# A change to a kernel

A Trainium2 kernel in Tile for eight cores. Each change is traced through the code before it is run; then its result is given, and at the end why.

## The inputs

From the reference program:

~~~python
D_MODEL = 1024
BATCH = 1
SEQ = 256
DEPTH = 2
GRID_W = 64
CTX_LEN = 256
N_MOD = 9
D_FF = 2816
NA_HEADS = 8
NA_HEAD_DIM = 64
NA_WIDTH = NA_HEADS * NA_HEAD_DIM
NA_KH = 8
NA_KW = 16
POOL_WINDOWS = (2, 4, 8, 16)
POOL_GROUPS = len(POOL_WINDOWS)
POOL_WIDTH = D_MODEL - NA_WIDTH
POOL_GROUP_DIM = POOL_WIDTH // POOL_GROUPS
EVEN_IN_WIDTH = 3 * NA_WIDTH + POOL_WIDTH
EVEN_MIX_WIDTH = NA_WIDTH + POOL_WIDTH
CONV_WIDTH = D_MODEL
CONV_K = 3
N_EVEN = (DEPTH + 1) // 2
N_ODD = DEPTH // 2
RMS_EPS = 1e-6
NEG_INF = -1e30
kernel_name = "hybrid_natten_pool_shortconv_dit"
_drawn_inputs = setup_float32
def setup_float32(seed: int = 0) -> dict:
    key = jax.random.key(0)
    ks = jax.random.split(key, 18)
    D = D_MODEL
    def nrm(k, shape, s):
        return jax.random.normal(k, shape, jnp.float32) * s
    return {
        "x": nrm(ks[0], (BATCH, SEQ, D), 1.0),
        "c": nrm(ks[1], (BATCH, D), 1.0),
        "ctx": nrm(ks[2], (BATCH, CTX_LEN, D), 1.0),
        "c_ctx": nrm(ks[3], (D,), 1.0),
        "mod_w": nrm(ks[4], (DEPTH, D, N_MOD * D), 0.5 * D ** -0.5),
        "mod_b": nrm(ks[5], (DEPTH, N_MOD * D), 0.01),
        "norm_g": 1.0 + nrm(ks[6], (DEPTH, 3, D), 0.02),
        "ffn_w13": nrm(ks[7], (DEPTH, 2, D, 2 * D_FF), D ** -0.5),
        "ffn_w2": nrm(ks[8], (DEPTH, 2, D_FF, D), D_FF ** -0.5),
        "even_w_in": nrm(ks[9], (N_EVEN, D, EVEN_IN_WIDTH), D ** -0.5),
        "even_w_out": nrm(ks[10], (N_EVEN, EVEN_MIX_WIDTH, D), EVEN_MIX_WIDTH ** -0.5),
        "na_rpb": nrm(ks[11], (N_EVEN, NA_HEADS, 2 * NA_KH - 1, 2 * NA_KW - 1), 0.1),
        "pool_w": nrm(ks[12], (N_EVEN, POOL_GROUPS, POOL_GROUP_DIM, POOL_GROUP_DIM), POOL_GROUP_DIM ** -0.5),
        "pool_scale": 1.0 + nrm(ks[13], (N_EVEN, POOL_WIDTH), 0.1),
        "conv_w_in": nrm(ks[14], (N_ODD, D, 3 * CONV_WIDTH), D ** -0.5),
        "conv_w": nrm(ks[15], (N_ODD, CONV_K, CONV_WIDTH), CONV_K ** -0.5),
        "conv_w_out": nrm(ks[16], (N_ODD, CONV_WIDTH, D), CONV_WIDTH ** -0.5),
        "final_g": 1.0 + nrm(ks[17], (D,), 0.02),
    }
def setup_float32(seed=0):
    import zlib
    import numpy as np
    out = dict(_drawn_inputs(seed))
    spreads = {}
    factors = {'mod_b': 3.06, 'norm_g': 3.816, 'na_rpb': 8.0, 'final_g': 2.892}
    for name, (base, spread) in spreads.items():
        noise = np.random.default_rng([zlib.crc32(name.encode()), seed]).standard_normal(out[name].shape)
        drawn = base * np.exp(spread * noise) if base else spread * noise
        out[name] = jnp.asarray(drawn.astype(out[name].dtype))
    for name, factor in factors.items():
        out[name] = (out[name] * factor).astype(out[name].dtype)
    return out
def setup_inputs():
    return {k: jnp.asarray(v).astype(jnp.bfloat16) for k, v in setup_float32(0).items()}
~~~

## The kernel

This version passes the check below. Parts that the changes do not touch are left out, as marked.

~~~python
import numpy as np
import ml_dtypes
from concourse import bass, mybir
BF = mybir.dt.bfloat16
F32 = mybir.dt.float32
FP = mybir.dt.float16
I32 = mybir.dt.int32
ACT = mybir.ActivationFunctionType
ALU = mybir.AluOpType
AX = mybir.AxisListType
ALL = ("core_a", "core_b", "hbm")
EPS = 1e-6
NEG = -1e30
HID = 352
RA, RB, RC = -3.334410949664985, 4.997395048512424, 0.37551865
# ... lines 16 to 25 left out
def _consts():
    ident = np.eye(128, dtype=np.float32)
# ... lines 28 to 46 left out
    epsm = np.zeros((128, 128), np.float32)
    for p in range(4):
        epsm[p] = np.float32(ml_dtypes.bfloat16(left))
        left -= np.float64(epsm[p, 0])
    base = np.concatenate([ident, anti, sel, epsm, mask.reshape(128, 256)], axis=1)
    return base.astype(ml_dtypes.bfloat16), a.astype(ml_dtypes.bfloat16)
def kernel(tc, ins, outs):
    nc = tc.nc
    out = outs[0]
    V, S, G, T, Q = nc.vector, nc.scalar, nc.gpsimd, nc.tensor, nc.sync
    pid = Q.partition_id()
    base_np, pool_np = _consts()
    base_c = nc.inline_tensor(base_np, name="base_const")
    pool_c = nc.inline_tensor(pool_np, name="pool_const")
    scr = nc.dram_tensor("rpb_scratch", [7, 128], BF)
    with (
        tc.sbuf_pool(name="wp", bufs=1) as wp,
        tc.sbuf_pool(name="mwp", bufs=2) as mwp,
        tc.sbuf_pool(name="cm", bufs=1) as cm,
        tc.sbuf_pool(name="wk", bufs=2) as wk,
        tc.psum_pool(name="ps", bufs=1) as pp,
    ):
        rcv = [cm.tile([128, 1024], BF, name=f"rcv{i}") for i in range(8)]
        hnb = [cm.tile([128, 8, 8, 16], FP, name=f"hn{i}") for i in range(10)]
        mdr = [cm.tile([128, 24, 2], F32, name=f"mdr{i}") for i in range(6)]
        fin = [cm.tile([128, 1024], BF, name=f"fin{i}") for i in range(2)]
        shared = [t[:] for t in rcv + hnb + mdr + fin]
# ... lines 74 to 80 stand in the diff
                nsem[0] += 1
                inc = cc.remote_dma_broadcast_einops(dst, src, remote_sem=sem, **kw)
                cc.wait_inc(sem, inc, acquire=[dst])
            def psum(tag, shape, dt=F32):
                return pp.tile(shape, dt, name="ps_" + tag, tag=tag)
            S.preload_act_table(ACT.Silu)
            base = cm.tile([128, 656], BF, name="base")
            S.dma_start(out=base[:], in_=base_c[:])
            rowsA = wk.tile([16, 128], BF, name="rowsA", bufs=1)
# ... lines 90 to 100 stand in the diff
            def load_mw(l, g):
                t = mwp.tile([128, 8, 384], BF, name="mw", tag="mw")
                v = ins["mod_w"][l].rearrange("(k p) n -> p k n", p=128)
                mwt[l, g] = t
                return [Q.dma_start(out=t[:], in_=v[:, :, bass.ds(pid * 384 + 3072 * g, 384)])]
            def after(inst, *loads):
                for load in loads:
                    for d in load():
                        tc.add_manual_dep(
# ... lines 110 to 120 stand in the diff
                v = ins["ffn_w13"][l, i].rearrange("(k p) n -> p k n", p=128)
                u = wp.tile([128, 3, 1024], BF, name=f"w2_{l}{i}")
                w = ins["ffn_w2"][l, i]
                w13t[l, i], w2t[l, i] = t, u
                return (
                    lambda: [Q.dma_start(out=t[:, :, 0:HID], in_=v[:, :, bass.ds(pid * HID, HID)])],
                    lambda: [Q.dma_start(out=t[:, :, HID:2 * HID], in_=v[:, :, bass.ds(pid * HID + 2816, HID)])],
                    lambda: [Q.dma_start(out=u[:, 0:2, :], in_=w[0:256].rearrange("(j p) n -> p j n", p=128)),
                             Q.dma_start(out=u[0:96, 2, :], in_=w[256:352])],
                )
            ldf = {(l, i): load_ffn(l, i) for l in range(2) for i in range(2)}
            ev = ins["even_w_in"][0].rearrange("(k p) n -> p k n", p=128)
            wkq = wp.tile([128, 8, 128], BF, name="wkq")
            wvu = wp.tile([128, 8, 128], BF, name="wvu")
            wcomb = wp.tile([128, 1024], BF, name="wcomb")
            wop = wp.tile([128, 1024], BF, name="wop")
            pq = Q.snap(pid // 2)
            pmat = wp.tile([128, 2, 256], BF, name="pmat")
            pw = wp.tile([64, 128], BF, name="pw")
            def load_kq():
                return [Q.dma_start(out=wkq[:, :, 0:64], in_=ev[:, :, bass.ds(pid * 64 + 512, 64)]),
                        Q.dma_start(out=wkq[:, :, 64:128], in_=ev[:, :, bass.ds(pid * 64, 64)])]
            def load_vu():
                return [Q.dma_start(out=wvu[:, :, 0:64], in_=ev[:, :, bass.ds(pid * 64 + 1024, 64)]),
                        Q.dma_start(out=wvu[:, :, 64:128], in_=ev[:, :, bass.ds(pid * 64 + 1536, 64)])]
            def load_eout():
                return [
                    Q.dma_start(out=pw[:], in_=ins["pool_w"][0, 0]),
                    Q.dma_start(out=wop[:], in_=ins["even_w_out"][0, bass.ds(pq * 128 + 512, 128), :]),
                    Q.dma_start(out=wcomb[0:64, :], in_=ins["even_w_out"][0, bass.ds(pid * 64, 64), :]),
                    Q.dma_start(out=pmat[:],
                                in_=pool_c[bass.ds(pq, 1), :, :].rearrange("o (j p) n -> p (o j) n", p=128)),
# ... lines 153 to 156 left out
            def load_cv(j):
                return lambda: [Q.dma_start(out=wcv[:, :, j, :], in_=cv[:, :, bass.ds(pid * 128 + 1024 * j, 128)])]
            def load_wco():
                return [Q.dma_start(out=wco[:], in_=ins["conv_w_out"][0])]
            ones = cm.tile([128, 128], BF, name="ones")
            V.memset(ones[:], 1.0 / 1024.0)
            one1 = cm.tile([128, 64], BF, name="one1")
# ... lines 164 to 167 left out
            S.activation(scf[:].rearrange("p k s -> p s k"), pA[:].rearrange("p (s k) -> p s k", s=2), ACT.Silu)
            sc = cm.tile([128, 8, 2, 2], BF, name="sc")
            V.tensor_copy(sc[:, :, 0, :], scf[:])
            V.tensor_tensor(sc[:, :, 1, :], scf[:], sc[:, :, 0, :], ALU.subtract)
            md = {}
            def warm(n):
                w = psum("w", [128, 512])
                for _ in range(n):
                    T.matmul(w[:], lhsT=ident, rhs=base[:, 0:512], start=True, stop=True)
            def mods(l, g):
                t = mwt[l, g]
                pm = psum("m", [128, 3, 2, 2])
                for j in range(3):
                    for k in range(8):
                        T.matmul(pm[:, j], lhsT=t[:, k, j * 128:(j + 1) * 128], rhs=sc[:, k],
                                 start=k == 0, stop=k == 7)
                pay = wk.tile([128, 3, 2], F32, name="mpay", tag="mpay")
                r = V.tensor_reduce(pay[:], pm[:].rearrange("p j h s -> p j s h"), AX.X, ALU.add)
                i = l * 3 + g
                bcast(mdr[i][:], pay[:], repeat="R p j s -> S p (R j) s")
                return r
            def mods_in(l, g):
                i = l * 3 + g
                m = cm.tile([128, 24, 2], F32, name=f"md{i}")
                bsrc = (colB if l == 0 else colC)[:, 24 * g:24 * g + 24]
                V.tensor_tensor(m[:], mdr[i][:], bsrc.unsqueeze(2).to_broadcast([128, 24, 2]), ALU.add)
                n = 2 if (l == 0 and g < 2) else 1
                gs = cm.tile([128, 2, 8], F32, name=f"gs{i}")
                for s in range(n):
                    V.scalar_tensor_tensor(gs[:, s, :], m[:, 8:16, s], 1.0, gcol(l, g), ALU.add, ALU.mult)
                gt = cm.tile([128, 2, 8], F32, name=f"gt{i}")
                for s in range(n):
                    V.tensor_scalar(gt[:, s, :], m[:, 16:24, s], 1.0 if g == 1 else 0.5, None, ALU.mult)
# ... lines 201 to 216 stand in the diff
            nr = [0]
            def a2a(ysb):
                i = nr[0] % 8
                nr[0] += 1
# ... lines 221 to 243 stand in the diff
                    return rstd(self.st, 16)
                def norm(self, shift):
                    r = self.rnorm()
                    xr = wk.tile([128, 8, 16], F32, name="xr", tag="xr")
                    V.tensor_tensor(xr[:], self.xg[:], r[:].unsqueeze(1).to_broadcast([128, 8, 16]), ALU.mult)
                    self.z = wk.tile([128, 8, 16], FP, name="z", tag="z", bufs=4)
                    return V.tensor_tensor(self.z[:], xr[:], bk(shift), ALU.add)
                def send(self):
                    return send_hn(self.z[:])
            def send_hn(z):
                i = nh[0] % 10
                nh[0] += 1
                bcast(hnb[i][:], z, repeat="R p k t -> S p R k t")
                return hnb[i]
            def evict_y(y0, y1):
                ysb = wk.tile([128, 1024], BF, name="ysb", tag="ysb", bufs=3)
                S.copy(ysb[:, 0:512], y0[:])
                e = V.tensor_copy(ysb[:, 512:1024], y1[:])
                return e, a2a(ysb[:])
            def ffn(hn, l, i, fill):
                w13, w2 = w13t[l, i], w2t[l, i]
                def at(n):
                    for f in fill.get(n, ()):
                        f()
                hs = []
                for m in range(3):
                    mp = MW[m]
                    ps = psum(f"ab{m}", [128, 2, 128])
                    for ab in range(2):
                        for k in range(8):
                            T.matmul(ps[0:mp, ab, :], lhsT=w13[:, k, ab * HID + m * 128:ab * HID + m * 128 + mp],
                                     rhs=hn[:, :, k, :], start=k == 0, stop=k == 7)
                        if ab == 0:
                            at(2 * m)
                    sa = wk.tile([128, 128], F32, name="sa", tag=f"sa{m}")
                    si = S.activation(sa[0:mp, :], ps[0:mp, 0, :], ACT.Silu)
                    if m == 0 and "early" in fill:
                        after(si, *fill["early"])
                    h = wk.tile([128, 128], BF, name="h", tag=f"h{m}")
                    V.tensor_tensor(h[0:mp, :], sa[0:mp, :], ps[0:mp, 1, :], ALU.mult)
                    hs.append(h)
                    at(2 * m + 1)
                ysb = wk.tile([128, 1024], BF, name="ysb", tag="ysb", bufs=3)
                for n in range(2):
                    y = psum(f"y{n}", [128, 512])
                    for m in range(3):
# ... lines 290 to 298 stand in the diff
            pX = psum("y0", [128, 8, 64], BF)
            for k in range(8):
                T.transpose(pX[:, k, :], xin[:, k * 128:(k + 1) * 128], ident[0:64, 0:64])
            xr4 = cm.tile([128, 4, 8, 16], F32, name="xr4")
# ... lines 303 to 343 stand in the diff
                V.tensor_tensor(xg[:], xn4[:, c4], bk(gs[:, s, :]), ALU.mult)
                z = wk.tile([128, 8, 16], FP, name="z", tag="z", bufs=4)
                zi = V.tensor_tensor(z[:], xg[:], bk(m[:, 0:8, s]), ALU.add)
# ... lines 347 to 407 stand in the diff
            def proj_vu(c, tag):
                ps = psum(tag, [128, 128])
                n = 128 if c < 2 else 64
# ... lines 411 to 417 stand in the diff
                T.transpose(pv[:, 0:n], vut[c][0:n], identh[0:n, 0:n])
# ... lines 419 to 456 stand in the diff
                V.reduce_max(nm[:], sps[i][:], AX.X, negate=True)
                pe = wk.tile([128, 512], FP, name="pe", tag="pe")
# ... lines 459 to 515 stand in the diff
            V.memset(zp[:, 0:1], 0.0)
            V.memset(zp[:, 257:258], 0.0)
            pj = [psum(f"ab{j}", [128, 2, 128]) for j in range(3)]
            cgs = cm.tile([128, 2, 128], F32, name="cgs")
            tap = lambda j: colC[:, 72 + j:73 + j]
            cb = [cm.tile([128, 128], F32, name=f"cb{c}") for c in range(2)]
            def conv_in(c, js):
                for j in js:
                    for k in range(8):
                        T.matmul(pj[j][:, c, :], lhsT=wcv[:, k, j, :], rhs=hn[c][:, :, k, :],
                                 start=k == 0, stop=k == 7)
            def conv_z(c):
                S.copy(cgs[:, c], pj[1][:, c])
                V.tensor_tensor(zp[:, 1 + 128 * c:129 + 128 * c], cgs[:, c], pj[2][:, c], ALU.mult)
            def conv_ab(c):
                a = wk.tile([128, 128], F32, name="ca", tag="ca")
                V.tensor_scalar(a[:], zp[:, 128 * c:128 * c + 128], tap(0), None, ALU.mult)
                V.scalar_tensor_tensor(cb[c][:], zp[:, 128 * c + 1:128 * c + 129], tap(1), a[:], ALU.mult, ALU.add)
            def conv_out(c):
                d = wk.tile([128, 128], F32, name="cd", tag="cd")
                V.scalar_tensor_tensor(d[:], zp[:, 128 * c + 2:128 * c + 130], tap(2), cb[c][:], ALU.mult, ALU.add)
                e = wk.tile([128, 128], BF, name="ce", tag="ce")
                V.tensor_tensor(e[:], d[:], pj[0][:, c], ALU.mult)
                ys = []
                for n in range(2):
                    y = psum(f"y{n}", [128, 512])
                    T.matmul(y[:], lhsT=e[:], rhs=wco[:, n * 512:(n + 1) * 512], start=True, stop=True)
                    ys.append(y)
                return evict_y(*ys)
            conv_in(0, (1, 2, 0))
            conv_z(0)
            conv_ab(0)
            mods(1, 2)
            conv_in(1, (1, 2))
            conv_z(1)
            conv_in(1, (0,))
            for c in range(2):
                e, rc = conv_out(c)
# ... lines 554 to 577 stand in the diff
                Q.dma_start(out=out[0, 128 * c:128 * c + 128, :], in_=fin[c][:])
            pays = [None, None]
            def final0():
# ... lines 581 to 588 stand in the diff
~~~

## The check

Each version is built for the chip and then run in the instruction-level simulator with its race detector on. The run must end, and the outputs must be finite and agree with the reference within bounds. A version can fail by a data race, a semaphore race, a deadlock, NaN or inf, wrong values, a read of memory that it has not written, or a refusal by the build. The simulator fills memory that was never written with NaN and refuses most reads of bytes that still belong to an earlier tile. Tile gives a tile its slot at its first write; tiles of one tag take their slots in the order in which the code first writes them, while other ready work may be reordered; a deadlock over slots is found when the kernel is built. The race detector takes semaphore waits and drains, with what follows from them, as order. Queue order serves between TensorE's matmuls and transposes, except in the row-tile case below; on another engine it does not order a compute instruction's write after an earlier compute instruction's read, whatever the distance. It also counts as data races, when nothing orders them, two engines on one PSUM bank and 32-partition quadrant, reads included; two matmuls from different row tiles of one tiling mode into one bank and quadrant; and two Pool instructions in which different Q7 cores both read or both write the same 16 partitions, the cores being counted from each operand's start partition. A wait on an engine's compute instruction covers its earlier compute instructions. Most reads of SBUF or PSUM bytes last written under another tensor's name are refused, padding included.

## Change 1, to the kernel above

~~~diff
--- before.py
+++ after.py
@@ -74,7 +74,7 @@
         groups = [list(range(8))]
         engines = {mybir.EngineType.PE, mybir.EngineType.DVE, mybir.EngineType.Activation,
                    mybir.EngineType.Pool, mybir.EngineType.SP}
-        with tc.manual_schedule(engines=engines), tc.collective(replica_groups=groups, shared_outs=shared, sems=38) as cc:
+        with tc.manual_schedule(engines=engines), tc.collective(replica_groups=groups, shared_outs=shared, sems=39) as cc:
             nsem = [0]
             def bcast(dst, src, **kw):
                 sem = cc.sems[nsem[0]]
@@ -90,11 +90,13 @@
             Q.dma_start(out=rowsA[0:8, :], in_=ins["c"][0].rearrange("(k p) -> k p", p=128))
             Q.dma_start(out=rowsA[8:16, :], in_=ins["c_ctx"][:].rearrange("(k p) -> k p", p=128))
             xin = wk.tile([64, 1024], BF, name="xin", bufs=1)
-            xpid = S.partition_id()
             for c4 in range(4):
-                src, eng, r = (ins["x"], S, xpid) if c4 < 2 else (ins["ctx"], Q, pid)
-                eng.dma_start(out=xin[16 * c4:16 * c4 + 16, :],
-                              in_=src[0, bass.ds(r * 16 + 128 * (c4 % 2), 16), :])
+                src = ins["x"] if c4 < 2 else ins["ctx"]
+                Q.dma_start(out=xin[16 * c4:16 * c4 + 16, :],
+                            in_=src[0, bass.ds(pid * 16 + 128 * (c4 % 2), 16), :])
+            rowsB = wk.tile([120, 128], BF, name="rowsB", bufs=1)
+            S.dma_start(out=rowsB[0:72, :], in_=ins["mod_b"][0].rearrange("(k p) -> k p", p=128))
+            S.dma_start(out=rowsB[72:120, :], in_=ins["norm_g"].rearrange("l g (k p) -> (l g k) p", p=128))
             ident, anti, sel = base[:, 0:128], base[:, 128:256], base[:, 256:272]
             epsm, maskc = base[:, 272:400], base[:, 400:656]
             mwt = {}
@@ -110,11 +112,9 @@
                             d.ins, inst.ins.name,
                             mybir.DependencyInfo(mybir.DependencyClass.Sync, mybir.DependencyReason.DATA),
                             reason="load window")
-            load_mw(0, 0)
-            rowsB = wk.tile([128, 128], BF, name="rowsB", bufs=1)
-            S.dma_start(out=rowsB[0:72, :], in_=ins["mod_b"][0].rearrange("(k p) -> k p", p=128))
-            S.dma_start(out=rowsB[72:120, :], in_=ins["norm_g"].rearrange("l g (k p) -> (l g k) p", p=128))
-            S.dma_start(out=rowsB[120:128, :], in_=ins["final_g"][:].rearrange("(k p) -> k p", p=128))
+            mw00 = mwp.tile([128, 8, 384], BF, name="mw", tag="mw")
+            mv = ins["mod_w"][0].rearrange("(k p) n -> p k n", p=128)
+            Q.dma_start(out=mw00[:, :, 0:256], in_=mv[:, :, bass.ds(pid * 256, 256)])
             w13t, w2t = {}, {}
             def load_ffn(l, i):
                 t = wp.tile([128, 8, 2 * HID], BF, name=f"w13_{l}{i}")
@@ -201,16 +201,16 @@
                 md[l, g] = (gs, m, gt)
             def bk(ap):
                 return ap.unsqueeze(2).to_broadcast([128, 8, 16])
-            def rstd(v, n):
-                y = wk.tile([128, n], F32, name="ny", tag=f"ny{n}")
+            def rstd(v, n, P=128):
+                y = wk.tile([P, n], F32, name="ny", tag=f"ny{n}")
                 V.tensor_scalar(y[:].bitcast(I32), v.bitcast(I32), -0.5, 1597463007.0, ALU.mult, ALU.add)
-                a = wk.tile([128, n], F32, name="na", tag=f"na{n}")
+                a = wk.tile([P, n], F32, name="na", tag=f"na{n}")
                 V.tensor_tensor(a[:], y[:], y[:], ALU.mult)
-                h = wk.tile([128, n], F32, name="nb", tag=f"nb{n}")
+                h = wk.tile([P, n], F32, name="nb", tag=f"nb{n}")
                 V.tensor_tensor(h[:], a[:], v, ALU.mult)
-                q = wk.tile([128, n], F32, name="nq", tag=f"nq{n}")
+                q = wk.tile([P, n], F32, name="nq", tag=f"nq{n}")
                 V.scalar_tensor_tensor(q[:], h[:], RA, h[:], ALU.add, ALU.mult)
-                r = wk.tile([128, n], F32, name="nr", tag=f"nr{n}")
+                r = wk.tile([P, n], F32, name="nr", tag=f"nr{n}")
                 V.scalar_tensor_tensor(r[:], q[:], RB, y[:], ALU.add, ALU.mult)
                 return r
             nh = [0]
@@ -221,23 +221,25 @@
                 bcast(rcv[i][:], ysb, rearrange="R (S t) d -> S (R t) d")
                 return rcv[i]
             class Chain:
-                def __init__(self, rc, x_old, gate, name):
-                    self.rc, self.x_old, self.gate, self.name = rc, x_old, gate, name
-                def res(self, gcols):
-                    ss = psum("s", [128, 256])
+                def __init__(self, rc, x_old, gate, name, tag):
+                    self.rc, self.x_old, self.gate, self.name, self.tag = rc, x_old, gate, name, tag
+                def res(self, norm=True):
+                    ss = psum(self.tag, [128, 256])
                     ps, self.st = ss[:, 0:128].rearrange("p (k t) -> p k t", k=8), ss[:, 128:144]
                     for k in range(8):
                         T.matmul(ps[:, k, :], lhsT=self.rc[:, k * 128:(k + 1) * 128], rhs=sel, start=True, stop=True)
-                    T.matmul(self.st, lhsT=epsm, rhs=one1[:, 0:16], start=True, stop=False)
+                    if norm:
+                        T.matmul(self.st, lhsT=epsm, rhs=one1[:, 0:16], start=True, stop=False)
                     t1 = wk.tile([128, 8, 16], F32, name="t1", tag="t1")
                     V.tensor_tensor(t1[:], ps, bk(self.gate), ALU.mult)
                     xn = cm.tile([128, 8, 16], F32, name=self.name)
                     V.tensor_tensor(xn[:], t1[:], self.x_old, ALU.add)
                     sq = wk.tile([128, 8, 16], BF, name="sq", tag="sq")
                     S.activation(sq[:], xn[:], ACT.Square)
-                    xg = wk.tile([128, 8, 16], F32, name="xg", tag="xg")
-                    V.tensor_tensor(xg[:], xn[:], bk(gcols), ALU.mult)
-                    self.x, self.sq, self.xg = xn, sq, xg
+                    self.x, self.sq = xn, sq
+                def scale(self, gcols):
+                    self.xg = wk.tile([128, 8, 16], F32, name="xg", tag="xg")
+                    V.tensor_tensor(self.xg[:], self.x[:], bk(gcols), ALU.mult)
                 def rnorm(self):
                     for k in range(8):
                         T.matmul(self.st, lhsT=ones[:], rhs=self.sq[:, k, :], start=False, stop=k == 7)
@@ -290,9 +292,8 @@
                         mp = MW[m]
                         T.matmul(y[:], lhsT=hs[m][0:mp, :], rhs=w2[0:mp, m, n * 512:(n + 1) * 512],
                                  start=m == 0, stop=m == 2)
+                        at(6 + 3 * n + m)
                     e = S.copy(ysb[:, n * 512:(n + 1) * 512], y[:])
-                    if n == 0:
-                        at(6)
                 if "evict" in fill:
                     after(e, *fill["evict"])
                 return a2a(ysb[:])
@@ -303,41 +304,50 @@
             V.tensor_copy(xr4[:].rearrange("p c k t -> p k c t"), pX[:].rearrange("p k (c t) -> p k c t", c=4))
             sq4 = wk.tile([128, 4, 8, 16], BF, name="sq4", bufs=1)
             S.activation(sq4[:], xr4[:], ACT.Square)
-            rowsC = wk.tile([76, 128], BF, name="rowsC", bufs=1)
+            rowsC = wk.tile([84, 128], BF, name="rowsC", bufs=1)
             S.dma_start(out=rowsC[0:72, :], in_=ins["mod_b"][1].rearrange("(k p) -> k p", p=128))
             S.dma_start(out=rowsC[72:75, :], in_=ins["conv_w"][0])
             S.dma_start(out=rowsC[75:76, :], in_=ins["pool_scale"][:, :])
+            S.dma_start(out=rowsC[76:84, :], in_=ins["final_g"][:].rearrange("(k p) -> k p", p=128))
             rrow = wk.tile([7, 128], BF, name="rrow", bufs=1)
             V.memset(rrow[:], 0.0)
             S.dma_start(out=rrow[:, 48:79], in_=ins["na_rpb"][0, 0, 4:11, :])
             S.dma_start(out=scr[:, :], in_=rrow[:])
+            Q.dma_start(out=mw00[:, :, 256:384], in_=mv[:, :, bass.ds(pid * 128 + 2048, 128)])
             ldf[0, 0][0]()
-            mi = mods(0, 0)
-            after(mi, ldf[0, 0][1])
-            braw = wk.tile([128, 2, 4, 64], BF, name="braw", bufs=1)
-            for i in range(2):
-                for r2 in range(2):
-                    Q.dma_start(out=braw[64 * r2:64 * r2 + 64, i],
-                                in_=bass.AP(scr, (2 - 2 * i + r2) * 128, [[1, 64], [128, 4], [1, 64]]))
             st4 = psum("s", [128, 64])
             T.matmul(st4[:], lhsT=epsm, rhs=one1[:], start=True, stop=False)
             for k in range(8):
                 T.matmul(st4[:], lhsT=ones[:], rhs=sq4[:, :, k, :], start=False, stop=k == 7)
-            pB = psum("y1", [128, 128], BF)
-            T.transpose(pB[:], rowsB[:], ident)
-            colB = cm.tile([128, 128], F32, name="colB")
+            pB = psum("y1", [128, 120], BF)
+            T.transpose(pB[:], rowsB[:], ident[0:120, 0:120])
+            colB = cm.tile([128, 120], F32, name="colB")
             V.tensor_copy(colB[:, 0:72], pB[:, 0:72])
-            V.tensor_scalar(colB[:, 72:128], pB[:, 72:128], RC, None, ALU.mult)
+            V.tensor_scalar(colB[:, 72:120], pB[:, 72:120], RC, None, ALU.mult)
             gcol = lambda l, i: colB[:, 72 + (l * 3 + i) * 8:72 + (l * 3 + i) * 8 + 8]
-            fg = colB[:, 120:128]
             r4 = rstd(st4[:], 64)
+            def mod_block(pm, j):
+                for k in range(8):
+                    T.matmul(pm, lhsT=mw00[:, k, j * 128:(j + 1) * 128], rhs=sc[:, k], start=k == 0, stop=k == 7)
+            pm = psum("m", [128, 3, 2, 2])
+            for j in range(2):
+                mod_block(pm[:, j], j)
+            pay = wk.tile([128, 3, 2], F32, name="mpay", tag="mpay")
+            mi = V.tensor_reduce(pay[:, 0:2], pm[:, 0:2].rearrange("p j h s -> p j s h"), AX.X, ALU.add)
+            after(mi, ldf[0, 0][1])
+            bcast(mdr[0][:, 0:16], pay[:, 0:2], repeat="R p j s -> S p (R j) s")
             xn4 = wk.tile([128, 4, 8, 16], F32, name="xn4", bufs=1)
-            V.tensor_tensor(xn4[:], xr4[:],
-                            r4[:].rearrange("p (c t) -> p c t", c=4).unsqueeze(2).to_broadcast([128, 4, 8, 16]),
-                            ALU.mult)
+            for c2 in (1, 0):
+                V.tensor_tensor(xn4[:, 2 * c2:2 * c2 + 2], xr4[:, 2 * c2:2 * c2 + 2],
+                                r4[:, 32 * c2:32 * c2 + 32].rearrange("p (c t) -> p c t", c=2).unsqueeze(2)
+                                .to_broadcast([128, 2, 8, 16]), ALU.mult)
+            warm(4)
             hn0 = [None] * 4
-            mods_in(0, 0)
-            gs, m, _ = md[0, 0]
+            m = cm.tile([128, 24, 2], F32, name="md0")
+            V.tensor_tensor(m[:, 0:16], mdr[0][:, 0:16], colB[:, 0:16].unsqueeze(2).to_broadcast([128, 16, 2]), ALU.add)
+            gs = cm.tile([128, 2, 8], F32, name="gs0")
+            for s in (1, 0):
+                V.scalar_tensor_tensor(gs[:, s, :], m[:, 8:16, s], 1.0, gcol(0, 0), ALU.add, ALU.mult)
             for c4 in (2, 3, 0, 1):
                 s = c4 // 2
                 xg = wk.tile([128, 8, 16], F32, name="xg", tag="xg")
@@ -347,61 +357,86 @@
                 if c4 == 2:
                     after(zi, ldf[0, 0][2])
                 hn0[c4] = send_hn(z[:])
+            mod_block(pm[:, 2], 2)
+            V.tensor_reduce(pay[:, 2:3], pm[:, 2:3].rearrange("p j h s -> p j s h"), AX.X, ALU.add)
+            bcast(mdr[0][:, 16:24], pay[:, 2:3], repeat="R p j s -> S p (R j) s")
+            gt = cm.tile([128, 2, 8], F32, name="gt0")
+            md[0, 0] = (gs, m, gt)
+            warm(7)
+            def gate0():
+                V.tensor_tensor(m[:, 16:24], mdr[0][:, 16:24],
+                                colB[:, 16:24].unsqueeze(2).to_broadcast([128, 8, 2]), ALU.add)
+                V.tensor_scalar(gt[:].rearrange("p s k -> p k s"), m[:, 16:24], 0.5, None, ALU.mult)
             xres = [xr4[:, c4] for c4 in range(4)]
-            pC = psum("y1", [128, 76], BF)
-            T.transpose(pC[:], rowsC[:], ident[0:76, 0:76])
-            colC = cm.tile([128, 76], F32, name="colC")
-            V.tensor_copy(colC[:], pC[:])
+            braw = wk.tile([128, 2, 4, 64], BF, name="braw", bufs=1)
+            for i in range(2):
+                for r2 in range(2):
+                    Q.dma_start(out=braw[64 * r2:64 * r2 + 64, i],
+                                in_=bass.AP(scr, (2 - 2 * i + r2) * 128, [[1, 64], [128, 4], [1, 64]]))
+            pC = psum("y1", [128, 84], BF)
+            T.transpose(pC[:], rowsC[:], ident[0:84, 0:84])
+            colC = cm.tile([128, 84], F32, name="colC")
+            V.tensor_copy(colC[:, 0:76], pC[:, 0:76])
+            V.tensor_scalar(colC[:, 76:84], pC[:, 76:84], RC, None, ALU.mult)
+            fg = colC[:, 76:84]
             bias = cm.tile([128, 2, 512], BF, name="bias")
             V.memset(bias[:, :, 256:512], 0.0)
-            for i in range(2):
-                V.tensor_tensor(bias[:, i, 0:256], braw[:, i].rearrange("p a b -> p (a b)"), maskc, ALU.add)
+            def bias_in():
+                for i in range(2):
+                    V.tensor_tensor(bias[:, i, 0:256], braw[:, i].rearrange("p a b -> p (a b)"), maskc, ALU.add)
             ch = [None] * 4
             hn1 = [None] * 4
-            def R(c, lg):
-                return lambda: ch[c].res(md[lg][0][:, c // 2, :])
+            def R(c):
+                return lambda: ch[c].res()
+            def X(c, lg):
+                return lambda: ch[c].scale(md[lg][0][:, c // 2, :])
             def N(c, lg, *loads):
                 return lambda: after(ch[c].norm(md[lg][1][:, 0:8, c // 2]), *loads)
             def start_chain(c, rc, lg, tag):
-                ch[c] = Chain(rc, xres[c], md[lg][2][:, c // 2, :], f"{tag}_{c}")
-            def fold():
+                ch[c] = Chain(rc, xres[c], md[lg][2][:, c // 2, :], f"{tag}_{c}", "sm"[c % 2])
+            fw = {}
+            def fold0():
                 pP = psum("m", [128, 64], BF)
                 T.transpose(pP[:], pw[:], ident[0:64, 0:64])
-                pwT = wk.tile([128, 64], BF, name="pwT", bufs=1)
-                V.tensor_scalar(pwT[:], pP[:], colC[:, 75:76], None, ALU.mult)
-                for n in range(2):
+                fw["t"] = wk.tile([128, 64], BF, name="pwT", bufs=1)
+                V.tensor_scalar(fw["t"][:], pP[:], colC[:, 75:76], None, ALU.mult)
+            def fold1(n):
+                def f():
                     pW = psum("m", [128, 512])
-                    T.matmul(pW[64:128, :], lhsT=pwT[:], rhs=wop[:, n * 512:(n + 1) * 512], start=True, stop=True)
+                    T.matmul(pW[64:128, :], lhsT=fw["t"][:], rhs=wop[:, n * 512:(n + 1) * 512], start=True, stop=True)
                     S.copy(wcomb[64:128, n * 512:(n + 1) * 512], pW[64:128, :])
+                return f
             lm = lambda l, g: (lambda: load_mw(l, g))
             L1 = (0, 1)
-            rc = ffn(hn0[2], 0, 0, {"early": [lm(0, 1)], "evict": [load_kq, load_vu]})
+            rc = ffn(hn0[2], 0, 0, {"early": [lm(0, 1)], "evict": [load_kq, load_vu], 5: [gate0]})
             start_chain(2, rc, (0, 0), "x1")
-            mods(0, 1)
-            rc = ffn(hn0[3], 0, 0, {1: [lambda: mods_in(0, 1)], 5: [R(2, L1)], 6: [N(2, L1)], "evict": [load_eout]})
+            rc = ffn(hn0[3], 0, 0, {1: [lambda: mods(0, 1)], 3: [R(2)], 5: [lambda: mods_in(0, 1), X(2, L1)],
+                                    7: [N(2, L1)], "evict": [load_eout]})
             start_chain(3, rc, (0, 0), "x1")
             hn1[2] = ch[2].send()
-            rc = ffn(hn0[0], 0, 0, {5: [R(3, L1)], 6: [N(3, L1)], "evict": [lm(0, 2), ldf[0, 1][0]]})
+            rc = ffn(hn0[0], 0, 0, {3: [bias_in], 4: [R(3)], 5: [X(3, L1)], 7: [N(3, L1)],
+                                    "evict": [lm(0, 2), ldf[0, 1][0]]})
             start_chain(0, rc, (0, 0), "x1")
             hn1[3] = ch[3].send()
-            rc = ffn(hn0[1], 0, 0, {1: [fold], 5: [R(0, L1)], 6: [N(0, L1, ldf[0, 1][1])]})
+            rc = ffn(hn0[1], 0, 0, {1: [fold0], 3: [fold1(0)], 4: [R(0)], 5: [X(0, L1), fold1(1)],
+                                    7: [N(0, L1, ldf[0, 1][1])]})
             start_chain(1, rc, (0, 0), "x1")
             hn1[0] = ch[0].send()
-            S.preload_act_table(ACT.Exp)
             kc = cm.tile([64, 4, 128], FP, name="kc")
             vc = cm.tile([128, 4, 64], FP, name="vc")
             qc = cm.tile([64, 2, 128], FP, name="qc")
             uc = cm.tile([128, 2, 64], FP, name="uc")
             order4 = (2, 3, 0, 1)
-            def proj_kq(c, tag):
-                ps = psum(tag, [64, 2, 128])
-                for j in range(2 if c < 2 else 1):
-                    for k in range(8):
-                        T.matmul(ps[:, j, :], lhsT=wkq[:, k, 64 * j:64 * j + 64], rhs=hn1[c][:, :, k, :],
-                                 start=k == 0, stop=k == 7)
-                S.copy(kc[:, c, :], ps[:, 0, :])
-                if c < 2:
-                    V.tensor_scalar(qc[:, c, :], ps[:, 1, :], 0.125, None, ALU.mult)
+            def proj_k(c, tag):
+                ps = psum(tag, [64, 128])
+                for k in range(8):
+                    T.matmul(ps[:], lhsT=wkq[:, k, 0:64], rhs=hn1[c][:, :, k, :], start=k == 0, stop=k == 7)
+                S.copy(kc[:, c, :], ps[:])
+            def proj_q(c, tag):
+                ps = psum(tag, [64, 128])
+                for k in range(8):
+                    T.matmul(ps[:], lhsT=wkq[:, k, 64:128], rhs=hn1[c][:, :, k, :], start=k == 0, stop=k == 7)
+                V.tensor_scalar(qc[:, c, :], ps[:], 0.125, None, ALU.mult)
             identh = cm.tile([128, 128], FP, name="identh")
             V.tensor_copy(identh[:], ident)
             vut = {}
@@ -411,7 +446,7 @@
                 for k in range(8):
                     T.matmul(ps[0:n, :], lhsT=wvu[:, k, 0:n], rhs=hn1[c][:, :, k, :], start=k == 0, stop=k == 7)
                 vut[c] = wk.tile([128, 128], FP, name="vut", tag="vut")
-                V.tensor_copy(vut[c][0:n], ps[0:n])
+                S.copy(vut[c][0:n], ps[0:n])
             def trans_vu(c, tag):
                 n = 128 if c < 2 else 64
                 pv = psum(tag, [128, 128], FP)
@@ -419,38 +454,37 @@
                 V.tensor_copy(vc[:, c, :], pv[:, 0:64])
                 if c < 2:
                     V.tensor_copy(uc[:, c, :], pv[:, 64:128])
-            proj_kq(2, "ab0")
+            proj_k(2, "ab0")
             proj_vu(2, "ab1")
-            proj_kq(3, "ab0")
-            proj_vu(3, "ab1")
-            trans_vu(2, "ab2")
-            trans_vu(3, "ab2")
-            R(1, L1)()
-            mods(0, 2)
-            N(1, L1, ldf[0, 1][2])()
-            hn1[1] = ch[1].send()
-            proj_kq(0, "ab0")
-            proj_vu(0, "ab1")
-            trans_vu(0, "ab2")
-            mods_in(0, 2)
+            proj_k(3, "ab2")
+            proj_vu(3, "m")
+            R(1)()
+            X(1, L1)()
+            trans_vu(2, "w")
+            S.preload_act_table(ACT.Exp)
             sps = [psum(f"y{i}", [128, 512]) for i in range(2)]
             for i in range(2):
                 T.matmul(sps[i][:], lhsT=anti, rhs=bias[:, i, :], start=True, stop=False)
+            N(1, L1, ldf[0, 1][2])()
+            hn1[1] = ch[1].send()
+            trans_vu(3, "w")
+            proj_q(0, "ab1")
+            proj_k(0, "ab0")
+            proj_vu(0, "ab2")
+            mods(0, 2)
             T.matmul(sps[0][:, 256:512], lhsT=qc[:, 0, :], rhs=kc[:, 2:4].rearrange("p c t -> p (c t)"),
                      start=False, stop=False)
             T.matmul(sps[0][:, 0:128], lhsT=qc[:, 0, :], rhs=kc[:, 0, :], start=False, stop=False)
-            proj_kq(1, "ab0")
+            trans_vu(0, "w")
+            proj_k(1, "ab0")
+            proj_q(1, "ab1")
             T.matmul(sps[0][:, 128:256], lhsT=qc[:, 0, :], rhs=kc[:, 1, :], start=False, stop=True)
+            proj_vu(1, "ab2")
             T.matmul(sps[1][:, 256:512], lhsT=qc[:, 1, :], rhs=kc[:, 2:4].rearrange("p c t -> p (c t)"),
                      start=False, stop=False)
             T.matmul(sps[1][:, 0:256], lhsT=qc[:, 1, :], rhs=kc[:, 0:2].rearrange("p c t -> p (c t)"),
                      start=False, stop=True)
-            proj_vu(1, "ab1")
-            trans_vu(1, "ab0")
             mix = cm.tile([128, 256], BF, name="mix")
-            pd = psum("ab2", [128, 256])
-            for j in range(2):
-                T.matmul(pd[64:128, :], lhsT=uc[:, j, :], rhs=pmat[:, j, :], start=j == 0, stop=j == 1)
             pes, dgs = [], []
             for i in range(2):
                 nm = wk.tile([128, 1], F32, name="nm", tag="nm")
@@ -459,57 +493,77 @@
                 sm = wk.tile([128, 1], F32, name="sm", tag="sm")
                 S.activation(pe[:], sps[i][:], ACT.Exp, bias=nm[:], scale=1.0, accum_out=sm[:])
                 pes.append((pe, sm))
+            S.preload_act_table(ACT.Silu)
+            trans_vu(1, "w")
+            def recip(i):
+                rs = wk.tile([128, 1], F32, name="rs", tag="rs")
+                V.reciprocal(rs[:], pes[i][1][:])
+                dg = wk.tile([128, 128], FP, name="dg", tag="dg")
+                V.tensor_scalar(dg[:], ident, rs[:], None, ALU.mult)
+                dgs.append(dg)
+            recip(0)
+            pd = psum("s", [128, 256])
+            for j in range(2):
+                T.matmul(pd[64:128, :], lhsT=uc[:, j, :], rhs=pmat[:, j, :], start=j == 0, stop=j == 1)
+            recip(1)
+            pts = []
+            for i in range(2):
+                pt = psum(("m", "ab2")[i], [128, 4, 128])
+                for j in range(4):
+                    T.matmul(pt[:, j, :], lhsT=pes[i][0][:, j * 128:(j + 1) * 128], rhs=dgs[i][:], start=True, stop=True)
+                p = wk.tile([128, 4, 128], FP, name="pts", tag="pts")
+                V.tensor_copy(p[:, 0:2], pt[:, 0:2])
+                S.copy(p[:, 2:4], pt[:, 2:4])
+                pts.append(p)
             V.tensor_copy(mix[64:128, :], pd[64:128, :])
             for i in range(2):
-                pe, sm = pes[i]
-                rs = wk.tile([128, 1], F32, name="rs", tag="rs")
-                V.reciprocal(rs[:], sm[:])
-                dg = wk.tile([128, 128], FP, name="dg", tag="dg")
-                V.tensor_scalar(dg[:], ident, rs[:], None, ALU.mult)
-                pt = psum(("m", "ab2")[i], [128, 4, 128])
+                po = psum(("w", "s")[i], [128, 128])
                 for j in range(4):
-                    T.matmul(pt[:, j, :], lhsT=pe[:, j * 128:(j + 1) * 128], rhs=dg[:], start=True, stop=True)
-                pts = wk.tile([128, 4, 128], FP, name="pts", tag="pts")
-                V.tensor_copy(pts[:, 0:2], pt[:, 0:2])
-                S.copy(pts[:, 2:4], pt[:, 2:4])
-                po = psum(("s", "w")[i], [128, 128])
-                for j in range(4):
-                    T.matmul(po[0:64, :], lhsT=vc[:, j, :], rhs=pts[:, j, :], start=j == 0, stop=j == 3)
+                    T.matmul(po[0:64, :], lhsT=vc[:, j, :], rhs=pts[i][:, j, :], start=j == 0, stop=j == 3)
                 V.tensor_copy(mix[0:64, i * 128:(i + 1) * 128], po[0:64, :])
+            ldn = [None, None]
+            for i in range(2):
                 ys = []
                 for n in range(2):
-                    y = psum(f"ab{n}", [128, 512])
+                    y = psum(("ab0", "ab1", "y0", "y1")[2 * i + n], [128, 512])
                     T.matmul(y[:], lhsT=mix[:, i * 128:(i + 1) * 128], rhs=wcomb[:, n * 512:(n + 1) * 512],
                              start=True, stop=True)
                     ys.append(y)
                 xres[i] = ch[i].x[:]
                 e, rc = evict_y(*ys)
                 start_chain(i, rc, L1, "x2")
-            S.preload_act_table(ACT.Silu)
-            after(e, lm(1, 0))
+            mods_in(0, 2)
             L = (0, 2)
             hn = [None, None]
-            for c in range(2):
-                R(c, L)()
-                N(c, L)()
-                hn[c] = ch[c].send()
+            def chains(L, l0, l1):
+                R(0)()
+                X(0, L)()
+                warm(2)
+                R(1)()
+                N(0, L, *l0)()
+                hn[0] = ch[0].send()
+                X(1, L)()
+                N(1, L, *l1)()
+                hn[1] = ch[1].send()
+                warm(5)
+            chains(L, [lm(1, 0)], [])
             def ffn_stage(l, i, lg, nx, e0, z0, z1):
                 for c in range(2):
                     xres[c] = ch[c].x[:]
-                rc = ffn(hn[0], l, i, {"evict": e0, 1: [lambda: mods_in(*nx)]})
+                rc = ffn(hn[0], l, i, {"evict": e0})
                 start_chain(0, rc, lg, f"x{l}{i}")
-                rc = ffn(hn[1], l, i, {5: [R(0, nx)], 6: [N(0, nx, *z0)]})
+                mods(*nx)
+                rc = ffn(hn[1], l, i, {3: [R(0)], 4: [lambda: mods_in(*nx)], 5: [X(0, nx)], 7: [N(0, nx, *z0)]})
                 start_chain(1, rc, lg, f"x{l}{i}")
                 hn[0] = ch[0].send()
-                R(1, nx)()
-            mods(1, 0)
-            ffn_stage(0, 1, (0, 2), (1, 0), ldf[1, 0][0:2], [lm(1, 1)], [])
-            mods(1, 1)
-            N(1, (1, 0), ldf[1, 0][2])()
-            hn[1] = ch[1].send()
-            ffn_stage(1, 0, (1, 0), (1, 1), [load_cv(1), load_cv(2), load_cv(0)], [lm(1, 2)], [])
-            N(1, (1, 1), load_wco, ldf[1, 1][0])()
-            hn[1] = ch[1].send()
+                warm(7)
+                R(1)()
+                X(1, nx)()
+                warm(3)
+                N(1, nx, *z1)()
+                hn[1] = ch[1].send()
+            ffn_stage(0, 1, (0, 2), (1, 0), ldf[1, 0][0:2], [lm(1, 1)], [ldf[1, 0][2]])
+            ffn_stage(1, 0, (1, 0), (1, 1), [load_cv(1), load_cv(2), load_cv(0)], [lm(1, 2)], [load_wco, ldf[1, 1][0]])
             for c in range(2):
                 xres[c] = ch[c].x[:]
             zp = cm.tile([128, 258], F32, name="zp")
@@ -554,24 +608,26 @@
                 start_chain(c, rc, (1, 1), "x5")
                 if c == 0:
                     conv_ab(1)
-            after(e, ldf[1, 1][1], ldf[1, 1][2])
+            after(e, ldf[1, 1][1])
             mods_in(1, 2)
             L = (1, 2)
-            for c in range(2):
-                R(c, L)()
-                N(c, L)()
-                hn[c] = ch[c].send()
+            chains(L, [ldf[1, 1][2]], [])
             for c in range(2):
                 xres[c] = ch[c].x[:]
             def final(c):
-                r = ch[c].rnorm()
-                z = wk.tile([128, 8, 16], BF, name="zo", tag="zo")
-                V.tensor_tensor(z[:], ch[c].xg[:], r[:].unsqueeze(1).to_broadcast([128, 8, 16]), ALU.mult)
+                xb = wk.tile([128, 8, 16], BF, name="xb", tag="xb")
+                V.tensor_tensor(xb[:], ch[c].x[:], bk(fg), ALU.mult)
+                st = psum("w", [16, 1])
+                T.matmul(st[:], lhsT=epsm[:, 0:16], rhs=one1[:, 0:1], start=True, stop=False)
+                for k in range(8):
+                    T.matmul(st[:], lhsT=ch[c].sq[:, k, :], rhs=ones[:, 0:1], start=False, stop=k == 7)
                 pf = psum("m", [16, 8, 128], BF)
                 for k in range(8):
-                    T.transpose(pf[:, k, :], z[:, k, :], ident)
+                    T.transpose(pf[:, k, :], xb[:, k, :], ident)
+                r = rstd(st[:], 1, 16)
                 pay = wk.tile([16, 1024], BF, name="fpay", tag="fpay")
-                V.tensor_copy(pay[:], pf[:].rearrange("t k p -> t (k p)"))
+                S.mul(pay[:, 0:512], pf[:, 0:4].rearrange("t k p -> t (k p)"), r[:])
+                V.tensor_scalar(pay[:, 512:1024], pf[:, 4:8].rearrange("t k p -> t (k p)"), r[:], None, ALU.mult)
                 return pay
             def gather(c, pay):
                 bcast(fin[c][:], pay[:], repeat="R t d -> S (R t) d")
@@ -581,8 +637,9 @@
                 pays[0] = final(0)
             rc = ffn(hn[0], 1, 1, {})
             start_chain(0, rc, (1, 2), "x6")
-            rc = ffn(hn[1], 1, 1, {5: [lambda: ch[0].res(fg)], 6: [final0]})
+            rc = ffn(hn[1], 1, 1, {3: [lambda: ch[0].res(False)], 7: [final0]})
             start_chain(1, rc, (1, 2), "x6")
             gather(0, pays[0])
-            ch[1].res(fg)
+            warm(6)
+            ch[1].res(False)
             gather(1, final(1))
~~~

### Trace

1. Hunks in order.
 - `sems=38` becomes 39.
 - `xin` loads all go to Q; `rowsB` becomes [120,128] and loads earlier.
 - `load_mw(0, 0)` becomes `mw00` (tag mw), loaded in two column parts.
 - `rstd` gets `P`.
 - `Chain` gets a PSUM tag, `res(norm)` and a separate `scale`.
 - `ffn` calls `at(6 + 3 * n + m)`.
 - `rowsC`/`colC` grow to 84 and take `final_g`; group (0,0) modulation is split into two broadcasts; `warm` calls are added.
 - `braw`, `bias_in` and the fold are moved or split.
 - Attention: `proj_k`/`proj_q`, tags w, s, m, y0, y1 reassigned.
 - `chains` and `ffn_stage` are rewritten.
 - `final` transposes before scaling; statistics go to a [16,1] tile in w.

2. Semaphores. Every `bcast` takes one. Modulation: five `mods` calls plus two parts for (0,0), 7. Sends: 4 + 4 + 2 + 2 + 2 + 2 = 16. `a2a`: 4 + 2 + 2 + 2 + 2 + 2 = 14. `gather`: 2. The total is 39, indices 0 to 38, as declared.

3. Split modulation indexing. Core R loads columns `pid * 256` to +255, so its block j is global block 2R+j. `"R p j s -> S p (R j) s"` with j=2 puts that at 2R+j, filling 0..15. The second part, `pid * 128 + 2048`, is block 16+R, sent to `mdr[0][:, 16:24]` with j=1. The layouts agree. `m[:, 0:16]` is read after the first acquire; the second broadcast writes other columns. `pay[:, 2:3]` is written while the first broadcast may still read `pay[:, 0:2]`; the bytes are disjoint.

4. Does the late third block break PSUM "m"? `pm` stays live until the reduce of `pm[:, 2:3]`. Between them stand only `warm(4)` (tag w) and vector work. Its `start=True` clears written bits but not data, as the Trainium skill's PSUM page states, and blocks 0 and 1 were already reduced. The next "m" tile is `mods(0, 1)` in the second ffn. Closed.

5. `gt0` timing. `gate0` runs at 5 of the first ffn; `ch[2].res` first reads it at 3 of the second. `m`, `gt` and `mdr` in the closure are not rebound in the printed kernel scope. `gt[:].rearrange("p s k -> p k s")` is [128,8,2], like `m[:, 16:24]`. Closed.

6. Weight ring, tag mw, two slots: mw00→0, (0,1)→1, (0,2)→0, (1,0)→1, (1,1)→0, (1,2)→1. (0,2) loads at the third ffn's evict, after `mod_block(pm[:, 2], 2)`. (1,0) loads at N(0) of `chains`, after `mods(0, 1)`. (1,1) loads at 7 of stage (0,1)'s second ffn, after `mods(0, 2)`; (1,2) one stage later, after `mods(1, 0)`. Each load also precedes its `mods` call in code. No slot cycle.

7. Constants. `rowsB` has 72+48 = 120 written rows, and `gcol` ends at 72+48 = 120. `rowsC` has 72+3+1+8 = 84. Only `colC[:, 76:84]` is multiplied by RC; taps 72..74 and pool scale 75 stay unscaled. y1 holds `pB`, then `pC`, both evacuated by V before the next.

8. Chain lifetimes. Even c uses "s", odd "m", live from `res` to `rstd(self.st, 16)`.
 - c=2: 3→7 of the second ffn in s. `mods(0, 1)` at 1 is in m.
 - c=3: 4→7 of the third ffn in m, no other m there.
 - c=0: 4→7 of the fourth in s; fold tiles in m come at 1, 3, 5, each copied out before the next.
 - c=1: `proj_vu(3, "m")` is copied out, then `R(1)`, then `N(1, ...)`; `mods(0, 2)` comes after N.
 - `chains`: s and m are both open, only `warm(2)` (w) between.
 - `ffn_stage`: `mods(*nx)` in m before the second ffn; `R(1)` after it.
 No tile is touched after its successor's first write.

9. Accumulation across the gap: `epsm` with `start=True, stop=False` is the last start in that bank; the `ones` matmuls add with `start=False`. Inserted y, fold and warm matmuls target other banks, so no written bits are cleared. The N matmuls at 7 fall inside group y0, in another bank; harmless.

10. `xg` and `sq` have two slots. In `chains`, xg(0) is read by N(0) before X(1), and sq(0), sq(1) take both slots. `mods_in` precedes X in each list: `5: [mods_in, X]`, `4` then `5`.

11. Attention banks.
 - ab0: `proj_k` 2, 0, 1, then y. ab1: `proj_vu(2)`, `proj_q` 0, 1, then y.
 - ab2: `proj_k(3)`, `proj_vu` 0, 1, then pt. m: chain 1, `mods(0, 2)`, pt. w: transposes 2, 3, 0, 1, then po.
 - s: `pd`, then the second po. Is `pd` read first? `V.tensor_copy(mix[64:128, :], pd[64:128, :])` precedes the po loop. Yes.
 - y0/y1: sps, read by max and Exp, then the second y pair.
 `vut` has two slots: `proj_vu(0)` follows `trans_vu(2)`, and `proj_vu(1)` follows `trans_vu(3)`. Sums in sps: q and k pieces cover 0..511 on top of the bias, with qc[:,1] and kc[:,1] written before use.

12. Are `bias` and the pool product ready? `braw` is queued on Q after the scratch write by S, and `bias_in` runs at 3 of the third ffn, before sps. `fold0` needs `pw`, loaded at the second ffn's evict; `fold1` writes both halves of `wcomb[64:128]` before the attention output.

13. Both S and V read one `pt` bank, and later one `pf` bank. The hardware faults on two engines in one bank and quadrant, reads included, but the framework serialises same-bank pairs within a tensor. Closed.

14. `final`. `sq[:, k, :]` is [128,16] stationary and `ones[:, 0:1]` is 1/1024, so `st` is [16,1]: the mean square per token plus epsilon, since each row of `epsm` is constant. `rstd` with P=16 gives [16,1], the per-partition scalar for `pf` [16,...]. RC is in `fg`. The scale on `S.mul` is a per-partition pointer; the ScalarE page allows a [P,1] scale. Whether the wrapper takes it as its constant argument is not shown; some risk remains. The order x·fg → bf16 → ·r adds one bf16 rounding, small.

15. In `final`, tag m serves `ch[1].res(False)`, evacuated by t1 before `pf`; w serves `warm(6)` then `st`. With `norm=False` the old `self.st` is never read. Closed.

16. Cross-core rings. Sends are still 0..15 over ten buffers: send 10 reuses `hnb[0]`, read in the first ffn, and its sender already holds later all-to-all data from every core. `rcv` reuse at the ninth is alike. Every remote wait follows, in program order, the matching sends, so no cycle across cores. On Q, each load's manual dependency points to an earlier compute instruction (`mi`, `zi`, N).

17. Row tiles: K=64 operands start at partition 0 as do the others, so no pair from different row tiles meets in one bank.

18. Weighing: no fault found. The riskiest new access is the second broadcast into `mdr[0][:, 16:24]`, closed by disjoint columns and its own semaphore; next is `S.mul` with an AP scale. The forecast is that the version passes.

Verdict before the run: it passes the check (chance of passing: 82 in 100).

### Result

The version passed the check.

## Why change 1 passed

A near version deadlocked:

~~~text
concourse.bass_interp.DeadlockException: Deadlock detected!
Tile ps_s_1126 (needed by I-1127, InstMatmult from kernel.py::230) is waiting for a slot of tag 's' of pool 'ps' (bufs=1); all of that tag's slots are held by ps_s_1105.
If the tiles on a line above must be live at the same time, raise bufs= for their tag or give some of them another tag.
Core 0, ins I-1128, InstMatmult from kernel.py::230 deadlocked waiting for instruction I-1127, InstMatmult from kernel.py::230 to start in instruction I-1128
Core 0, ins I-1129, InstMatmult from kernel.py::230 deadlocked waiting for instruction I-1127, InstMatmult from kernel.py::230 to start in instruction I-1129
[cut]
~~~

From that version to this one:

~~~diff
--- before.py
+++ after.py
@@ -222,12 +222,13 @@
                 return rcv[i]
             class Chain:
-                def __init__(self, rc, x_old, gate, name):
-                    self.rc, self.x_old, self.gate, self.name = rc, x_old, gate, name
-                def res(self):
-                    ss = psum("s", [128, 256])
+                def __init__(self, rc, x_old, gate, name, tag):
+                    self.rc, self.x_old, self.gate, self.name, self.tag = rc, x_old, gate, name, tag
+                def res(self, norm=True):
+                    ss = psum(self.tag, [128, 256])
                     ps, self.st = ss[:, 0:128].rearrange("p (k t) -> p k t", k=8), ss[:, 128:144]
                     for k in range(8):
                         T.matmul(ps[:, k, :], lhsT=self.rc[:, k * 128:(k + 1) * 128], rhs=sel, start=True, stop=True)
-                    T.matmul(self.st, lhsT=epsm, rhs=one1[:, 0:16], start=True, stop=False)
+                    if norm:
+                        T.matmul(self.st, lhsT=epsm, rhs=one1[:, 0:16], start=True, stop=False)
                     t1 = wk.tile([128, 8, 16], F32, name="t1", tag="t1")
                     V.tensor_tensor(t1[:], ps, bk(self.gate), ALU.mult)
@@ -393,5 +394,5 @@
                 return lambda: after(ch[c].norm(md[lg][1][:, 0:8, c // 2]), *loads)
             def start_chain(c, rc, lg, tag):
-                ch[c] = Chain(rc, xres[c], md[lg][2][:, c // 2, :], f"{tag}_{c}")
+                ch[c] = Chain(rc, xres[c], md[lg][2][:, c // 2, :], f"{tag}_{c}", "sm"[c % 2])
             fw = {}
             def fold0():
@@ -637,8 +638,8 @@
             rc = ffn(hn[0], 1, 1, {})
             start_chain(0, rc, (1, 2), "x6")
-            rc = ffn(hn[1], 1, 1, {3: [R(0)], 7: [final0]})
+            rc = ffn(hn[1], 1, 1, {3: [lambda: ch[0].res(False)], 7: [final0]})
             start_chain(1, rc, (1, 2), "x6")
             gather(0, pays[0])
             warm(6)
-            R(1)()
+            ch[1].res(False)
             gather(1, final(1))
~~~

The easiest place to break is `chains`. It runs `R(0)()`, `X(0, L)()`, `warm(2)` and `R(1)()` before `N(0, L, *l0)()`. `rnorm` in that N still has to add into `self.st`, a slice of the tile that `R(0)` took, so two chain tiles are live at once.

Every PSUM tag here has one slot (`bufs=1`). The line that keeps the order possible is `"sm"[c % 2]` in `start_chain`, read by `psum(self.tag, [128, 256])`. Chain 0 sits in "s", chain 1 in "m".

The near version had `psum("s", [128, 256])` for both. Its message says `ps_s_1126` waits for the only slot of tag 's', held by `ps_s_1105`, at a `res` matmul. The holder can be released only by chain 0's N, whose TensorE work comes after chain 1's matmuls. The message does not name the chains; the first `chains` call is the likely pair, because every earlier N precedes the next "s" tile.

The deciding rule is one slot per tag while `tc.manual_schedule` holds each engine to the written order, from the code and the message. Tag "m" is free there: `mods(0, 2)` and the first `pt` are read out beforehand. Tile found this cycle at build, so the near version was never run in the simulator.

`res(False)` omits an unused `epsm` matmul. That part alone was not run.

On a chip. No chip run of this version is shown, and a pass in the simulator leaves that open.

The trace in hindsight. The forecast was right; step 8 decided it, giving s and m to the two chains open together.

False steps. Step 1, "transposes before scaling": `xb` is multiplied by `fg` before the transpose; only `r` comes after. Step 4, "only `warm(4)` (tag w) and vector work": four `send_hn(z[:])` broadcasts also stand there, none touching "m". Step 3 names `m[:, 0:16]`, but the buffer that the first broadcast acquires is `mdr[0][:, 0:16]`, from which `m` is computed. Step 8, "only `warm(2)` (w) between": `X(0, L)` stands there too, and it touches SBUF only. Step 11 lists tag "m" from chain 1 on and omits `proj_vu(3, "m")`, which step 8 has. Step 16, "each load's manual dependency": `ldf[0, 0][0]()`, `braw` and the second `mw00` part have none, and `si` and `e` also serve as anchors.

The recount gives 7 + 16 + 14 + 2 = 39.

Step 12 gave only issue order for scratch before `braw`, across two queues. Step 14 rested on left-out `one1` values and doubted `S.mul`; the pass settles that doubt.

To carry over. When a change starts a second chain before the first chain's last accumulation, check that their PSUM tiles do not share a one-slot tag, and that the second tag's earlier tiles have been read out by then.
